# A change to a kernel

A Trainium2 kernel in Tile. Each change is traced through the code before it is run; then its result is given, and at the end why.

## The inputs

From the reference program:

~~~python
D_MODEL = 1024
BATCH = 1
SEQ = 256
DEPTH = 2
CHUNK = 64
Q_BLOCK = 128
SSD_HEADS = 8
SSD_HEAD_DIM = 64
SSD_WIDTH = SSD_HEADS * SSD_HEAD_DIM
SSD_GROUPS = 2
SSD_STATE = 128
SSD_CONV = 4
SSD_CHUNK = CHUNK
DIFF_HEADS = 4
DIFF_HEAD_DIM = 64
DIFF_V_DIM = 2 * DIFF_HEAD_DIM
DIFF_WIDTH = DIFF_HEADS * DIFF_V_DIM
ROT_DIM = DIFF_HEAD_DIM // 4
ROPE_THETA = 500000.0
MIX_WIDTH = SSD_WIDTH + DIFF_WIDTH
CONV_CH = SSD_WIDTH + 2 * SSD_GROUPS * SSD_STATE
QK_WIDTH = DIFF_HEADS * 2 * DIFF_HEAD_DIM
IN_SPLITS = (SSD_WIDTH, SSD_WIDTH + CONV_CH, SSD_WIDTH + CONV_CH + SSD_HEADS,
             SSD_WIDTH + CONV_CH + SSD_HEADS + QK_WIDTH,
             SSD_WIDTH + CONV_CH + SSD_HEADS + 2 * QK_WIDTH)
IN_COLS = SSD_WIDTH + CONV_CH + SSD_HEADS + 2 * QK_WIDTH + DIFF_WIDTH
D_FF = 2816
FFN_RES_WEIGHT = 0.5
DEEPNORM_ALPHA = (2 * DEPTH) ** 0.25
DEEPNORM_BETA = (8 * DEPTH) ** -0.25
N_SUB = 3
LN_EPS = 1e-5
~~~

The reference program's inputs, by name, type and shape:

~~~text
x: float32 [1, 256, 1024]
c: float32 [1, 1024]
positions: int32 [1, 256]
w_ada: float32 [2, 1024, 9216]
b_ada: float32 [2, 9216]
w_ffn_in: float32 [2, 2, 1024, 5632]
w_ffn_out: float32 [2, 2, 2816, 1024]
w_in: float32 [2, 1024, 3080]
conv_w: float32 [2, 4, 1024]
conv_b: float32 [2, 1024]
dt_bias: float32 [2, 8]
a_log: float32 [2, 8]
d_skip: float32 [2, 8]
ssd_norm_w: float32 [2, 512]
diff_lambda: float32 [2, 4, 64]
subln_w: float32 [2, 128]
w_out: float32 [2, 1024, 1024]
ln_g: float32 [2, 3, 1024]
ln_b: float32 [2, 3, 1024]
~~~

## The kernel

This version passes the check below. Parts that the changes do not touch are left out, as marked.

~~~python
import math
from contextlib import ExitStack
import numpy as np
import concourse.bass as bass
import concourse.tile as tile
from concourse import mybir
from concourse.masks import make_identity
from concourse._compat import with_exitstack
F32 = mybir.dt.float32
F32R = mybir.dt.float32r
BF16 = mybir.dt.bfloat16
I32 = mybir.dt.int32
AF = mybir.ActivationFunctionType
ALU = mybir.AluOpType
AX = mybir.AxisListType
PSUM = bass.MemoryType.PSUM
P = 128
D = 1024
KT = D // P
SEQ = 256
T = SEQ // P
DEPTH = 2
DFF = 2816
BC = 256
NB = DFF // BC
N_SUB = 3
ALPHA = (2 * DEPTH) ** 0.25
EPS = 1e-5
HEADS = 8
HD = 64
CHUNK = 64
ROPE_THETA = 500000.0
# ... lines 33 to 43 stand in the diff
    ctx: ExitStack,
    tc: tile.TileContext,
    x_in: bass.AP,
    c_in: bass.AP,
    positions: bass.AP,
    w_ada: bass.AP,
# ... lines 50 to 58 left out
    ssd_norm_w: bass.AP,
    diff_lambda: bass.AP,
    subln_w: bass.AP,
    w_out: bass.AP,
    ln_g: bass.AP,
    ln_b: bass.AP,
# ... lines 65 to 78 stand in the diff
        return wp.tile([P] + list(shape), dt, tag="w", name=name)
    def mps(name):
        return pms.tile([P, 512], F32, tag="ms", name=name)
# ... lines 82 to 88 stand in the diff
        PE.matmul(o, lhsT=lh, rhs=rh, start=first, stop=False)
        PE.matmul(o, lhsT=lh, rhs=rl, start=False, stop=False)
        PE.matmul(o, lhsT=ll, rhs=rh, start=False, stop=last)
    def split(src, hi, lo):
        S.copy(hi, src)
        V.tensor_tensor(lo, src, f(hi), op=ALU.subtract)
# ... lines 95 to 97 left out
    G.memset(ones, 1.0)
    tri = cp.tile([P, P], F32, name="tri")
    G.affine_select(out=tri, in_=ones, compare_op=ALU.is_ge, fill=0.0, base=0,
                    pattern=[[1, P]], channel_multiplier=-1)
    gtm = cp.tile([P, P], F32, name="gtm")
    G.affine_select(out=gtm, in_=ones, compare_op=ALU.is_gt, fill=0.0, base=0,
                    pattern=[[-1, P]], channel_multiplier=1)
    neghalf = cp.tile([P, 16], F32, name="neghalf")
    G.memset(neghalf, -0.5)
    xs = cp.tile([P, T, D], F32, name="xs")
    uH = cp.tile([P, T, KT, P], F32R, name="uH")
    uL = cp.tile([P, T, KT, P], F32R, name="uL")
    def rstd(ms, n, name):
        r = sm.tile([P, 16], F32, tag="rs", name=name)
        G.tensor_tensor(r[:, :n], ms, neghalf[:, :n], op=ALU.pow)
        return r
    items = []
    pos = {"load": 0, "hi": 0, "lo": 0}
    raws, tiles, done = {}, {}, {}
    late = []
    def plan(kind, key, src):
        done[kind, key] = 2 * len(items) + 2
        items.append((kind, key, src))
    def issue_loads(upto):
        while pos["load"] < min(upto, 2 * len(items)):
            n = pos["load"]
            i, h = divmod(n, 2)
            kind, key, src = items[i]
            half = src.rearrange("(h k p) c -> h p k c", h=2, p=P)[h]
            raw = rp.tile([P, 4, BC] if kind == "cols" else [P, 1, D], F32, tag="raw", name=f"raw_{key}_{h}")
            nc.sync.dma_start(raw, half)
# ... lines 129 to 131 left out
    G.affine_select(out=sel4, in_=ones[:, 0:4], compare_op=ALU.is_equal, fill=0.0, base=0,
                    pattern=[[-32, 4]], channel_multiplier=1)
    sel2 = cp.tile([P, 2], F32, name="sel2")
    G.tensor_tensor(sel2, sel4[:, 0:2], sel4[:, 2:4], op=ALU.add)
    sel = []
    for h in range(2):
        sl = cp.tile([P, P], F32, name=f"sel{h}")
        V.tensor_scalar(sl, ones, sel2[:, h:h + 1], None, op0=ALU.mult)
        sel.append(sl)
    def hi_step():
        n = pos["hi"]
        i, h = divmod(n, 2)
        kind, key, _ = items[i]
        if kind in ("ada", "adp"):
            return False
        issue_loads(n + 1)
        ht = wtile([4, BC] if kind == "cols" else [D], f"h{key}_{h}", F32R)
        lt = wtile([4, BC] if kind == "cols" else [D], f"l{key}_{h}", F32R)
        tiles.setdefault((kind, key), []).append((ht, lt))
        keep(S.copy(ht, raws[n]), "a")
        pos["hi"] += 1
        return True
    def hi(n):
        for _ in range(n):
            if pos["hi"] >= 2 * len(items) or pos["hi"] >= pos["load"] or not hi_step():
                return
    def step(n=1):
        for _ in range(n):
            k = pos["lo"]
            if k >= 2 * len(items):
                return
            i, h = divmod(k, 2)
            kind, key, _ = items[i]
            issue_loads(k + 1)
            if kind in ("ada", "adp"):
                pos["hi"] = max(pos["hi"], k + 1)
                (ada_step if kind == "ada" else adp_step)(key, raws.pop(k), h)
            else:
                if pos["hi"] <= k:
                    hi_step()
                ht, lt = tiles[kind, key][h]
# ... lines 173 to 188 stand in the diff
        upto(kind, key)
        return tiles.pop((kind, key))
    def flush():
        while late:
            late.pop(0)()
    cT = cp.tile([P, KT], F32, name="cT")
    cw = cp.tile([P, KT, 32], F32, name="cw")
    bcol = []
    def setup_cond():
        crow = tp.tile([KT, P], F32, tag="row8", name="crow", bufs=1)
        nc.sync.dma_start(crow, c_in.rearrange("o (k p) -> (o k) p", p=P))
        brs = []
        for l in range(DEPTH):
            br = tp.tile([72, P], F32, tag=f"brow{l}", name=f"br{l}", bufs=1)
            brs.append(br)
            nc.sync.dma_start(br, b_ada[l].rearrange("(r p) -> r p", p=P))
        nc.sync.dma_start(xs[:, 0, :], x_in[0, 0:P, :])
        issue_loads(AHEAD)
        nc.sync.dma_start(xs[:, 1, :], x_in[0, P:2 * P, :])
        pc = mps("pc")
        PE.transpose(pc[:, :KT], crow, ident[:KT, :KT])
        S.activation(cT, pc[:, :KT], AF.Silu)
        V.tensor_copy(cw, cT.unsqueeze(2).broadcast_to([P, KT, 32]))
        for l in range(DEPTH):
            pb = mps(f"pb{l}")
            PE.transpose(pb[:, :72], brs[l], ident[:72, :72])
            bt = cp.tile([P, 72], F32, name=f"bcol{l}")
            V.tensor_copy(bt, pb[:, :72])
            bcol.append(bt)
    mods, gates, adas = {}, {}, {}
    def plan_ada(l, ch, q, pe=False):
        plan("adp" if pe else "ada", (l, ch, q), w_ada[l, q * 256:(q + 1) * 256, ch * D:(ch + 1) * D])
# ... lines 221 to 224 left out
    def ada_step(key, raw, k):
        l, ch, q = key
        kt = 2 * q + k
        s, w = divmod(ch, 3)
        if kt == 0:
            adas[l, ch] = wtile([D], f"ada{l}_{ch}")
            if w == 2:
                G.memset(adas[l, ch], 0.0)
                nc.sync.dma_start(adas[l, ch][0:1, :], b_ada[l, ch * D:(ch + 1) * D].unsqueeze(0))
        acc = adas[l, ch]
        if kt == 0 and w < 2:
            keep(V.tensor_scalar(acc, raw, cT[:, 0:1], None, op0=ALU.mult), "v")
        else:
            keep(V.scalar_tensor_tensor(acc, raw, cT[:, kt:kt + 1], acc, op0=ALU.mult, op1=ALU.add), "v")
        if kt == KT - 1:
            late.append(lambda: ada_post(l, s, w, adas.pop((l, ch))))
    adp = {"free": None}
    def adp_step(key, raw, k):
        l, ch, q = key
        kt = 2 * q + k
        s, w = divmod(ch, 3)
        if kt == 0:
            if (l, s) == (0, 0):
# ... lines 248 to 254 stand in the diff
                gb = hp.tile([33, 512], F32, tag="hL", name=f"gb{l}_{ch}")
                adp["bias"] = gb
                for h in range(2):
                    c0 = ch * D + h * 512
                    nc.sync.dma_start(gb[32 * h:32 * h + 1, :], b_ada[l, c0:c0 + 512].unsqueeze(0))
        pa = adp[l, ch]
        for h in range(2):
            j = 32 * (2 * k + h)
            PE.matmul(pa[j:j + 32, :], lhsT=cw[:, kt, :], rhs=raw[:, h * 512:(h + 1) * 512],
                      start=(q == 0), stop=(q == 3), tile_position=(0, j))
        if kt == KT - 1:
            late.append(lambda: adp_post(l, s, w, adp.pop((l, ch))))
    def adp_post(l, s, w, pa):
        ch = 3 * s + w
        cpy = wtile([512], f"adc{l}_{ch}")
        S.copy(cpy, pa)
        if w == 2:
            adp["free"] = None
            gr = wtile([D], f"gate{l}_{s}")
            gates[l, s] = gr
            half = 1.0 if s == 1 else 0.5
            for h in range(2):
                pp = mps(f"pg{l}_{s}_{h}")
                PE.matmul(pp, lhsT=sel[h], rhs=cpy, start=True, stop=False)
                PE.matmul(pp, lhsT=ones[32 * h:32 * h + 1, :], rhs=adp["bias"][32 * h:32 * h + 1, :],
                          start=False, stop=True)
                V.tensor_scalar(gr[:, h * 512:(h + 1) * 512], pp, 1.0, half, op0=ALU.add, op1=ALU.mult)
            return
        pp = mps(f"pm{l}_{ch}")
        for k in range(4):
            PE.matmul(pp[:, k:8:4], lhsT=cpy[:, k * P:(k + 1) * P], rhs=sel2, start=True, stop=True)
        mod_cols(l, s, w, pp)
    def mod_cols(l, s, w, pp):
        ch = 3 * s + w
        if w == 0:
            mods[l, s] = sm.tile([P, 2, KT], F32, tag="mod", name=f"mod{l}_{s}", bufs=3)
        md = mods[l, s]
        bc = bcol[l][:, ch * KT:(ch + 1) * KT]
        if w == 0:
            V.tensor_tensor(md[:, 0, :], pp[:, :KT], bc, op=ALU.add)
        else:
            V.scalar_tensor_tensor(md[:, 1, :], pp[:, :KT], 1.0, bc, op0=ALU.add, op1=ALU.add)
    def ada_post(l, s, w, acc):
        ch = 3 * s + w
        if w == 2:
            gr = wtile([D], f"gate{l}_{s}")
            gates[l, s] = gr
            half = 1.0 if s == 1 else 0.5
            for h in range(2):
                pp = mps(f"pg{l}_{s}_{h}")
                PE.matmul(pp, lhsT=ones, rhs=acc[:, h * 512:(h + 1) * 512], start=True, stop=True)
                V.tensor_scalar(gr[:, h * 512:(h + 1) * 512], pp, 1.0, half, op0=ALU.add, op1=ALU.mult)
            return
        pr = mps(f"pr{l}_{ch}")
        for j in range(4):
            PE.matmul(pr[32 * j:32 * j + 32, 0:256], lhsT=ones[:, 0:32], rhs=acc[:, j * 256:(j + 1) * 256],
                      start=True, stop=True, tile_position=(0, 32 * j))
        cpy = wtile([256], f"adc{l}_{ch}")
        S.copy(cpy, pr[:, 0:256])
        pp = mps(f"pm{l}_{ch}")
        for k in range(2):
            PE.matmul(pp[:, k:8:2], lhsT=cpy[:, k * P:(k + 1) * P], rhs=sel4, start=True, stop=True)
        mod_cols(l, s, w, pp)
    HALF = (slice(0, 512), slice(512, 1024))
    junk = cp.tile([P, 512], BF16, name="junk")
    def neg_mean(total, name, other=None):
        m = sm.tile([P, 2], F32, tag="nm", name="nm" + name)
        if other is None:
            V.tensor_scalar(m[:, 0:1], total, -1.0 / (32 * D), None, op0=ALU.mult)
        else:
            V.tensor_scalar(m[:, 0:1], total, other, -1.0 / (32 * D), op0=ALU.add, op1=ALU.mult)
        V.tensor_scalar(m[:, 1:2], m[:, 0:1], 32.0, None, op0=ALU.mult)
        return m
# ... lines 328 to 375 stand in the diff
        for h in range(2):
            V.tensor_reduce(s1[:, h:h + 1], xs[:, t, HALF[h]], axis=AX.X, op=ALU.add)
# ... lines 378 to 384 stand in the diff
        lb = wtile([D], f"lb{l}_{s}")
        nc.sync.dma_start(lb, ln_b[l, s].partition_broadcast(P))
        slb = sm.tile([P, 1], F32, tag="slb", name=f"slb{l}_{s}", bufs=2)
        S.activation(lb, lb, AF.Identity, accum_out=slb)
        return lg, lb, slb
    def next_sub(l, s):
# ... lines 391 to 436 stand in the diff
            mm3(o, uH[:, t, kt, :], uL[:, t, kt, :], wh[:, kt % 4, :], wl[:, kt % 4, :], kt == 0, kt == KT - 1)
    def form_b(o, w, j):
        sl = slice(j * P, (j + 1) * P)
        for kt in range(KT):
            wh, wl = w[kt // 4]
            mm3(o, wh[:, kt % 4, sl], wl[:, kt % 4, sl], uH[:, :, kt, :], uL[:, :, kt, :], kt == 0, kt == KT - 1)
    class Ffn:
        def __init__(self, l, s, ada):
            self.l, self.s = l, s
            self.win, self.wout = w_ffn_in[l, s // 2], w_ffn_out[l, s // 2]
            self.nm = f"{l}{s}"
            self.wa, self.hts, self.wos, self.oa = {}, {}, {}, {}
            self.accs = [None, None]
            self.ada = list(ada)
# ... lines 451 to 453 left out
        def plan_out(self, b):
            plan("rows", f"o{self.nm}_{b}", self.wout[b * BC:(b + 1) * BC, :])
# ... lines 456 to 458 left out
        def plan_rest(self):
            n = NB - NA - 1
            for b in range(NA, NB):
# ... lines 462 to 472 left out
                self.mark = getattr(self, "mark", {})
                self.mark[b] = 2 * len(items)
            self.plan_out(NB - 1)
        def weights(self, b):
            return take("cols", f"g{self.nm}_{b}"), take("cols", f"u{self.nm}_{b}")
        def htile(self, b):
            self.hts[b] = (hp.tile([P, 2, SEQ], F32R, tag="hH", name=f"hH{self.nm}_{b}"),
                           hp.tile([P, 2, SEQ], F32R, tag="hL", name=f"hL{self.nm}_{b}"))
        def evac(self, o, name):
            sg = tp.tile([P, BC], F32, tag="sg", name="sg" + name)
            S.activation(sg, o[:, 0:BC], AF.Silu)
            hf = tp.tile([P, BC], F32, tag="hf", name="hf" + name)
            V.tensor_tensor(hf, o[:, BC:2 * BC], sg, op=ALU.mult)
            return hf
# ... lines 487 to 493 left out
        def evac_a(self, t, b):
            self.oa[t, b] = self.evac(self.oa[t, b], f"a{self.nm}_{t}{b}")
        def turn_a(self, t, b):
            hf = self.oa.pop((t, b))
            if t == 0:
                self.htile(b)
            hH, hL = self.hts[b]
            pt = mps(f"ph{self.nm}_{t}{b}")
            for j in range(2):
                PE.transpose(pt[:, j * P:(j + 1) * P], hf[:, j * P:(j + 1) * P], ident)
            ptv = pt[:, 0:BC].rearrange("p (j c) -> p j c", j=2)
            split(ptv, hH[:, :, t * P:(t + 1) * P], hL[:, :, t * P:(t + 1) * P])
# ... lines 506 to 513 stand in the diff
            if b not in self.wos:
                self.wos[b] = take("rows", f"o{self.nm}_{b}")
            hH, hL = self.hts[b]
            wh, wl = self.wos[b][j]
# ... lines 518 to 524 stand in the diff
            if b < NB - NDEF:
                self.out_mm(1, b, j)
        def rest(self, nxt):
            w0 = self.mark[NA]
            seq = [(1, b) for b in range(NA)]
            ev = [(0, b) for b in range(1, NA)] + seq
            prev = (0, 0)
            for i, (t, b) in enumerate(seq):
                self.mm_a(t, b)
                self.turn_a(*prev)
                self.evac_a(*ev[i])
                prev = ev[i]
                step((w0 - pos["lo"]) * (i + 1) // (len(seq) + 1))
                flush()
            for e in ev[len(seq):]:
                self.turn_a(*prev)
                self.evac_a(*e)
# ... lines 542 to 544 left out
            upto("rows", f"o{self.nm}_{0}")
# ... lines 546 to 548 left out
            rows = None
            for b in range(NA, NB):
                step(self.mark[b] - pos["lo"])
                w = self.weights(b)
                self.htile(b)
                if b == NB - 1:
                    rows = ln_rows(self.l, self.s)
                    target = done["rows", f"o{self.nm}_{b}"] + (PRE if nxt else 0)
                else:
                    target = self.mark[b + 1]
                for j in range(2):
                    step((target - pos["lo"] + 1 - j) // (2 - j))
                    o = gps(f"ob{self.nm}_{b}{j}")
                    form_b(o[:, 0:BC], w[0], j)
                    form_b(o[:, BC:2 * BC], w[1], j)
                    self.out_both(b - 1, j)
                    hf = self.evac(o, f"b{self.nm}_{b}{j}")
                    hH, hL = self.hts[b]
                    split(hf, hH[:, j, :], hL[:, j, :])
                    flush()
# ... lines 569 to 585 stand in the diff
    cs_t = cp.tile([P, T, 2, 8], F32, name="cs_t")
    lam_t = cp.tile([P, DEPTH], F32, name="lam_t")
    nega = cp.tile([P, DEPTH * HEADS], F32, name="nega")
    dtb = cp.tile([P, DEPTH * HEADS], F32, name="dtb")
    dsk = cp.tile([P, DEPTH * HEADS], F32, name="dsk")
    def setup_mixer():
        inv = np.float32(ROPE_THETA) ** (-np.arange(8, dtype=np.float32) * np.float32(2.0) / np.float32(16))
        posi = sm.tile([P, T], I32, tag="posi", name="posi", bufs=1)
        for t in range(T):
            nc.sync.dma_start(posi[:, t:t + 1], positions[0:1, t * P:(t + 1) * P].rearrange("o p -> p o"))
        posf = sm.tile([P, T], F32, tag="posf", name="posf", bufs=1)
        V.tensor_copy(posf, posi)
        ang = sm.tile([P, T, 8], F32, tag="ang", name="ang", bufs=1)
        for j in range(8):
            V.tensor_scalar(ang[:, :, j], posf, float(inv[j]), None, op0=ALU.mult)
        MAGIC = 12582912.0
        kk = sm.tile([P, T, 8], F32, tag="kk", name="kk", bufs=1)
        V.tensor_scalar(kk, ang, inv2pi, None, op0=ALU.mult)
        V.tensor_scalar(kk, kk, MAGIC, None, op0=ALU.add)
        V.tensor_scalar(kk, kk, MAGIC, None, op0=ALU.subtract)
        c1 = 6.28125
        c2 = float(np.float32(np.float32((2 * math.pi - c1) * 2 ** 20).astype(np.int32)) / 2 ** 20)
        c3 = 2 * math.pi - c1 - c2
        for cc in (c1, c2, c3):
            V.scalar_tensor_tensor(ang, kk, -cc, ang, op0=ALU.mult, op1=ALU.add)
        V.tensor_scalar(ang, ang, 3.1415925, -3.1415925, op0=ALU.min, op1=ALU.max)
        S.activation(cs_t[:, :, 1, :], ang, AF.Sin)
        sh = sm.tile([P, T, 8], F32, tag="sh", name="sh", bufs=1)
        S.activation(sh, ang, AF.Sin, scale=0.5)
        V.tensor_tensor(sh, sh, sh, op=ALU.mult)
        V.tensor_scalar(cs_t[:, :, 0, :], sh, -2.0, 1.0, op0=ALU.mult, op1=ALU.add)
        nc.sync.dma_start(nega, a_log.rearrange("l h -> (l h)").partition_broadcast(P))
        nc.sync.dma_start(dtb, dt_bias.rearrange("l h -> (l h)").partition_broadcast(P))
        nc.sync.dma_start(dsk, d_skip.rearrange("l h -> (l h)").partition_broadcast(P))
        lt = wtile([DEPTH * 2, 2, 64], "dl")
        nc.sync.dma_start(lt.rearrange("p a b d -> p (a b d)"),
                          diff_lambda.rearrange("l r d -> (l r d)").partition_broadcast(P))
        S.activation(nega, nega, AF.Exp)
        V.tensor_scalar(nega, nega, -1.0, None, op0=ALU.mult)
        V.tensor_scalar(dsk, dsk, 0.5, None, op0=ALU.mult)
        V.tensor_tensor(lt[:, :, 0, :], lt[:, :, 0, :], lt[:, :, 1, :], op=ALU.mult)
        le = sm.tile([P, DEPTH * 2], F32, tag="le", name="le", bufs=1)
        V.tensor_reduce(le, lt[:, :, 0, :], axis=AX.X, op=ALU.add)
        S.activation(le, le, AF.Exp)
        for l in range(DEPTH):
            li = 0.8 - 0.6 * math.exp(-0.3 * l)
            V.tensor_tensor(lam_t[:, l:l + 1], le[:, 2 * l + 1:2 * l + 2], le[:, 2 * l:2 * l + 1], op=ALU.subtract)
            V.tensor_scalar(lam_t[:, l:l + 1], lam_t[:, l:l + 1], li, None, op0=ALU.subtract)
    class Mixer:
        def __init__(self, l, ada):
            self.l, self.ada = l, ada
            self.win, self.wo2d = w_in[l], w_out[l]
            self.nm = f"x{l}"
            self.w, self.o = {}, {}
            self.qk = None
        def plan_cols(self, key, c0):
            plan("cols", key + self.nm, self.win[:, c0:c0 + BC])
        def plan(self):
            for i, c0 in enumerate((Q0, Q0 + BC, K0, K0 + BC)):
                self.plan_cols(f"qk{i}", c0)
        def plan_rest(self):
# ... lines 647 to 653 left out
            for q in (2, 3, 0, 1):
                plan("rows", f"w{q}{self.nm}", self.wo2d[q * 256:(q + 1) * 256, :])
# ... lines 656 to 660 left out
                    self.w[k] = take("cols", f"qk{k}{self.nm}")
                form_a(o[:, j * BC:(j + 1) * BC], t, self.w[k])
            self.o[i, t] = o
        def evac(self, i, t):
            S.copy(self.qk[i][:, t, :], self.o.pop((i, t)))
        def start(self):
# ... lines 667 to 674 stand in the diff
        l, qk, nm = mx_.l, mx_.qk, mx_.nm
        s = 1
        win = w_in[l]
        lam_init = 0.8 - 0.6 * math.exp(-0.3 * l)
        cvr = tp.tile([40, P], F32, tag="cvr", name="cvr" + nm, bufs=1)
        nc.sync.dma_start(cvr[0:32, :], conv_w[l].rearrange("i (c p) -> (i c) p", p=P))
        nc.sync.dma_start(cvr[32:40, :], conv_b[l].rearrange("(c p) -> c p", p=P))
        wdt = sm.tile([P, KT, HEADS], F32, tag="wdt", name="wdt" + nm, bufs=1)
        nc.sync.dma_start(wdt, win[:, DT0:DT0 + HEADS].rearrange("(k p) c -> p k c", p=P))
        snw = tp.tile([P, 512], F32, tag="snw", name="snw" + nm, bufs=1)
        nc.sync.dma_start(snw, ssd_norm_w[l].partition_broadcast(P))
        sbw = tp.tile([P, P], F32, tag="sbw", name="sbw" + nm, bufs=1)
        nc.sync.dma_start(sbw, subln_w[l].partition_broadcast(P))
        qkT = [wtile([4, SEQ], f"qkT{nm}_{i}") for i in range(2)]
        qT, kT = qkT
        def rope(i, t):
            qv = qk[i][:, t, :].rearrange("p (m d) -> p m d", m=8)
            tr = sm.tile([P, 4, 8, 8], F32, tag="rope", name=f"rope{nm}_{i}{t}", bufs=1)
# ... lines 693 to 699 left out
            V.tensor_tensor(t1, tr[:, 0], tr[:, 1], op=ALU.subtract)
            V.tensor_tensor(t2, tr[:, 2], tr[:, 3], op=ALU.add)
        def turn_qk(i, t):
            pt = mps(f"pqk{nm}_{i}{t}")
            for p_ in range(4):
                PE.transpose(pt[:, p_ * P:(p_ + 1) * P], qk[i][:, t, p_ * P:(p_ + 1) * P], ident)
            S.copy(qkT[i][:, :, t * P:(t + 1) * P], pt.rearrange("p (a b) -> p a b", a=4))
        xcx = wtile([4, SEQ], "xcx" + nm)
        xcb = wtile([4, SEQ], "xcb" + nm)
        cv = sm.tile([P, 5, 8], F32, tag="cv", name="cv" + nm, bufs=1)
# ... lines 710 to 738 left out
        def sx(name):
            return sm.tile(bcs, F32, tag="sx", name=name + nm, bufs=6)
        def dt_mm():
# ... lines 742 to 755 left out
            S.activation(de, da, AF.Exp, scale=-1.0)
            return dx, de
        def dt_finish(dx, de):
            dd = sx("dd")
            V.tensor_scalar(dd, de, 2.0, None, op0=ALU.add)
# ... lines 761 to 766 left out
            for n in (15, 13, 11, 9, 7, 5, 3):
                V.scalar_tensor_tensor(dd, dd, 1.0 / n, dz2, op0=ALU.add, op1=ALU.mult)
            V.scalar_tensor_tensor(dd, dd, 1.0, dz, op0=ALU.add, op1=ALU.mult)
            V.tensor_scalar(dx, dx, 0.0, None, op0=ALU.max)
            V.scalar_tensor_tensor(dt, dd, 2.0, dx, op0=ALU.mult, op1=ALU.add)
# ... lines 772 to 774 left out
        def tok_mm(n, t):
# ... lines 776 to 780 left out
            if t == T - 1:
# ... lines 782 to 784 left out
        def kept(i, name):
            return hp.tile([P, 512], F32, tag="hL" if i else "hH", name=name + nm)
        def brief(name):
            return tp.tile([P, 512], F32, tag="u", name=name + nm)
        def yc(t, half):
            if (t, half) not in ycat:
                ycat[t, half] = kept(half, f"yc{t}{half}")
            return ycat[t, half]
        at = {}
# ... lines 794 to 807 stand in the diff
            scv = at[t]
            pr = [wtile([4, nk], f"pr{nm}_{t}{j}") for j in range(2)]
# ... lines 810 to 820 stand in the diff
            pr, ssum = at[t]
            V.reciprocal(ssum, ssum)
            V.tensor_scalar(ssum[:, 4:8], ssum[:, 4:8], lam_t[:, l:l + 1], None, op0=ALU.mult)
            for h in range(4):
                V.tensor_scalar(pr[1][:, h, :], pr[1][:, h, :], ssum[:, 4 + h:5 + h], None, op0=ALU.mult)
                V.scalar_tensor_tensor(pr[0][:, h, :], pr[0][:, h, :], ssum[:, h:h + 1], pr[1][:, h, :],
                                       op0=ALU.mult, op1=ALU.add)
            at[t] = pr[0]
        def turn_a(t):
            aT = wtile([T, 4, P], f"aT{nm}_{t}")
            for kt in range(t + 1):
                pt = mps(f"paT{nm}_{t}{kt}")
                for h in range(4):
                    PE.transpose(pt[:, h * P:(h + 1) * P], at[t][:, h, kt * P:(kt + 1) * P], ident)
                S.copy(aT[:, kt], pt.rearrange("p (h k) -> p h k", h=4))
            at[t] = aT
        def av(t, vt):
            aT = at.pop(t)
            po = mps(f"po{nm}_{t}")
            for h in range(4):
                for kt in range(t + 1):
                    PE.matmul(po[:, h * P:(h + 1) * P], lhsT=aT[:, kt, h, :], rhs=vt[kt][:, h * P:(h + 1) * P],
                              start=(kt == 0), stop=(kt == t))
            sq = brief(f"sqo{t}")
            so = sm.tile([P, 4], F32, tag="so", name=f"so{nm}_{t}")
            for h in range(4):
                S.activation(sq[:, h * P:(h + 1) * P], po[:, h * P:(h + 1) * P], AF.Square, accum_out=so[:, h:h + 1])
            V.tensor_scalar(so, so, 1.0 / P, EPS, op0=ALU.mult, op1=ALU.add)
            r = rstd(so, 4, f"ro{nm}_{t}")
# ... lines 850 to 854 left out
        ecs = sm.tile([P, 16], F32, tag="ecs", name="ecs" + nm, bufs=1)
# ... lines 856 to 877 left out
        def turn_x(t):
            pt = mps(f"pxs{nm}_{t}")
# ... lines 880 to 914 left out
        def y_mm(t):
            mt = ssd.pop(t)
            pd = mps(f"pd{nm}_{t}")
            for h in range(HEADS):
                PE.matmul(pd[:, h * HD:(h + 1) * HD], lhsT=mt[:, h, :], rhs=xd[:, t, h * HD:(h + 1) * HD],
                          start=True, stop=True)
            yvt.append(kept(t, f"yv{t}"))
            V.tensor_tensor(yvt[t], pd, xk[:, t, :], op=ALU.add)
        def gate_z(t):
            o = zv.pop(("z", t))
            yv = yvt[t]
            zt = brief(f"zt{t}")
            S.activation(zt, o, AF.Tanh, scale=0.5)
            V.scalar_tensor_tensor(zt, zt, 1.0, o, op0=ALU.add, op1=ALU.mult)
            V.tensor_tensor(yv, yv, zt, op=ALU.mult)
            sy = sm.tile([P, 2], F32, tag="sy", name=f"sy{nm}_{t}")
            for g in range(2):
                gs = slice(g * 256, (g + 1) * 256)
                S.activation(zt[:, gs], yv[:, gs], AF.Square, accum_out=sy[:, g:g + 1])
            V.tensor_scalar(sy, sy, 0.25 / 256.0, EPS, op0=ALU.mult, op1=ALU.add)
            r = rstd(sy, 2, f"ry{nm}_{t}")
# ... lines 936 to 939 left out
        def to_feature(t, half):
            y = yc(t, half)
            pt = mps(f"py{nm}_{t}{half}")
            for k in range(4):
                PE.transpose(pt[:, k * P:(k + 1) * P], y[:, k * P:(k + 1) * P], ident)
            split(pt.rearrange("p (k c) -> p k c", k=4), uH[:, t, 4 * half:4 * half + 4, :],
                  uL[:, t, 4 * half:4 * half + 4, :])
        wo = {}
        accs = {}
        def proj(t, half):
            if t not in accs:
                accs[t] = aps(f"acc{nm}_{t}")
            for k in range(4 * half, 4 * half + 4):
                if k // 2 not in wo:
                    wo[k // 2] = take("rows", f"w{k // 2}{nm}")
# ... lines 955 to 961 stand in the diff
        mx_.proj(0, 1)
        pcv = mps("pcv" + nm)
        PE.transpose(pcv[:, :40], cvr, ident[:40, :40])
        V.tensor_copy(cv.rearrange("p a b -> p (a b)"), pcv[:, :40])
        V.tensor_scalar(snw, snw, 0.5, None, op0=ALU.mult)
        V.tensor_scalar(sbw, sbw, 1.0 - lam_init, None, op0=ALU.mult)
        split(wdt, wdh, wdl)
        rope(0, 0)
        mx_.evac(1, 0)
        turn_qk(0, 0)
        step(2)
# ... lines 973 to 976 left out
        mx_.evac(0, 1)
        rope(0, 1)
        step(2)
        dtp = dt_mm()
        mx_.evac(1, 1)
# ... lines 982 to 986 left out
        step(2)
# ... lines 988 to 991 left out
        step(2)
# ... lines 993 to 997 left out
        step(2)
# ... lines 999 to 1008 left out
        vt = [kept(t, f"vt{t}") for t in range(T)]
        seg_pre(1)
        seg_mul(0)
        step(2)
        combine(1)
        S.copy(vt[0], zv.pop(("v", 0)))
        turn_x(0)
        step(2)
# ... lines 1017 to 1023 left out
        S.copy(vt[1], zv.pop(("v", 1)))
# ... lines 1025 to 1028 left out
        upto("rows", f"w2{nm}")
# ... lines 1030 to 1033 left out
        upto("rows", f"w3{nm}")
        tok_mm("z", 1)
        to_feature(0, 0)
        upto("rows", f"w0{nm}")
        proj(0, 1)
        upto("rows", f"w1{nm}")
        proj(0, 0)
        rows = ln_rows(l, s)
        gate_z(1)
        to_feature(1, 1)
        to_feature(1, 0)
        proj(1, 1)
# ... lines 1046 to 1054 stand in the diff
        g = [plan_gate(l, s) for s in range(N_SUB)]
        last = l + 1 == DEPTH
        subs += [Ffn(l, 0, m[1] + (g[0] + m[2] if l == 0 else m[2])), Mixer(l, g[1]),
                 Ffn(l, 2, g[2] + ([] if last else plan_mod(l + 1, 0) + plan_gate(l + 1, 0)))]
    for a in plan_mod(0, 0):
        plan_ada(*a, pe=True)
    n0 = 2 * len(items)
    for sub in subs:
# ... lines 1063 to 1076 stand in the diff
        'dt_bias', 'a_log', 'd_skip', 'ssd_norm_w', 'diff_lambda', 'subln_w', 'w_out', 'ln_g', 'ln_b']
_OUTS = [((1, 256, 1024), 'float32')]
def kernel(**inputs):
    import numpy as _np
    import concourse.bacc as _bacc
    import concourse.tile as _tile
# ... lines 1083 to 1085 left out
    arrays, args = {}, []
    for name in _INS:
        a = _np.ascontiguousarray(inputs[name])
        arrays[f"in_{name}_dram"] = a
        args.append(nc.dram_tensor(f"in_{name}_dram", a.shape, _mybir.dt.from_np(a.dtype), kind="ExternalInput").ap())
    for i, (shape, dtype) in enumerate(_OUTS):
        dt = _mybir.dt.from_np(_np.dtype(dtype))
        args.append(nc.dram_tensor(f"out_{i}_dram", shape, dt, kind="ExternalOutput").ap())
    with _tile.TileContext(nc) as tc:
        kernel_body(tc, *args)
# ... lines 1096 to 1098 left out
~~~

## The check

Each version is built for the chip and then run in the instruction-level simulator with its race detector on. The run must end, and the outputs must be finite and agree with the reference within bounds. A version can fail by a data race, a semaphore race, a deadlock, NaN or inf, wrong values, a read of memory that it has not written, or a refusal by the build. The simulator fills memory that was never written with NaN and refuses most reads of bytes that still belong to an earlier tile. Tile gives a tile its slot at its first write; tiles of one tag take their slots in the order in which the code first writes them, while other ready work may be reordered; a deadlock over slots is found when the kernel is built.

## Change 1, to the kernel above

~~~diff
--- before.py
+++ after.py
@@ -33,11 +33,12 @@
 Z0, X0, DT0, Q0, K0, V0 = 0, 512, 1536, 1544, 2056, 2568
 NA = 2
 NDEF = 4
-NW = 27
-NRAW = 8
-AHEAD = 8
+NW = 26
+NRAW = 9
+AHEAD = 9
 DIRECT = False
 PRE = 4
+EARLY = 3
 LAG = 1
 @with_exitstack
 def kernel_body(
@@ -65,14 +66,25 @@
     out: bass.AP,
 ):
     nc = tc.nc
-    V, S, G, PE = nc.vector, nc.scalar, nc.gpsimd, nc.tensor
+    G, PE = nc.gpsimd, nc.tensor
+    class Queue:
+        strict = False
+        def __init__(self, engine):
+            self.engine = engine
+        def __getattr__(self, op):
+            emit = getattr(self.engine, op)
+            def run(*args, **kwargs):
+                ins = emit(*args, **kwargs)
+                return tc.keep_in_program_order(ins) if Queue.strict else ins
+            return run
+    V, S = Queue(nc.vector), Queue(nc.scalar)
     cp = ctx.enter_context(tc.tile_pool(name="cp", bufs=1))
     wp = ctx.enter_context(tc.tile_pool(name="wp", bufs=NW))
     rp = ctx.enter_context(tc.tile_pool(name="rp", bufs=NRAW))
     hp = ctx.enter_context(tc.tile_pool(name="hp", bufs=NDEF + LAG))
     tp = ctx.enter_context(tc.tile_pool(name="tp", bufs=2))
     sm = ctx.enter_context(tc.tile_pool(name="sm", bufs=3))
-    pacc = ctx.enter_context(tc.tile_pool(name="pacc", bufs=2, space=PSUM))
+    pacc = ctx.enter_context(tc.tile_pool(name="pacc", bufs=4, space=PSUM))
     pgu = ctx.enter_context(tc.tile_pool(name="pgu", bufs=2, space=PSUM))
     pms = ctx.enter_context(tc.tile_pool(name="pms", bufs=2, space=PSUM))
     def wtile(shape, name, dt=F32):
@@ -82,7 +94,7 @@
     def gps(name):
         return pgu.tile([P, 512], F32, tag="gu", name=name)
     def aps(name):
-        return pacc.tile([P, D], F32, tag="acc", name=name)
+        return [pacc.tile([P, 512], F32, tag="acc", name=f"{name}_{h}") for h in range(2)]
     def f(ap):
         return ap.bitcast(F32)
     def mm3(o, lh, ll, rh, rl, first, last):
@@ -173,16 +185,12 @@
                 keep(V.tensor_tensor(lt, raws.pop(k), f(ht), op=ALU.subtract), "v")
             pos["lo"] += 1
             issue_loads(k + 1 + AHEAD)
-    behind = {}
-    def mark(v=None, a=None):
-        if v is not None:
-            behind["v"] = v.ins.name
-        if a is not None:
-            behind["a"] = a.ins.name
+    stream = {}
+    def order(ins, name):
+        tc.add_manual_dep(ins.ins, name, mybir.DependencyInfo(
+            mybir.DependencyClass.NoSync, mybir.DependencyReason.SCHED_ONLY), reason="order of issue")
     def keep(ins, e):
-        if e in behind:
-            tc.add_manual_dep(ins.ins, behind[e], mybir.DependencyInfo(
-                mybir.DependencyClass.NoSync, mybir.DependencyReason.DATA), reason="order of issue")
+        stream[e] = ins.ins.name
     def upto(kind, key):
         step(done[kind, key] - pos["lo"])
     def take(kind, key):
@@ -248,7 +256,7 @@
                 adp[l, ch] = gps(f"adp{l}_{ch}")
             elif adp["free"] is None:
                 two = aps(f"adp{l}_{ch}")
-                adp[l, ch], adp["free"] = two[:, 0:512], two[:, 512:1024]
+                adp[l, ch], adp["free"] = two
             else:
                 adp[l, ch], adp["free"] = adp["free"], None
             if w == 2:
@@ -328,48 +336,47 @@
     def sum_sq(src, m, name):
         ss = sm.tile([P, 2], F32, tag="css", name="ss" + name)
         for h in range(2):
-            mark(a=S.activation(junk, src[:, HALF[h]], AF.Square, bias=m[:, 0:1], scale=1.0 / 32,
-                                accum_out=ss[:, h:h + 1]))
+            S.activation(junk, src[:, HALF[h]], AF.Square, bias=m[:, 0:1], scale=1.0 / 32,
+                                accum_out=ss[:, h:h + 1])
         return ss
     def rstd_of(ss, name):
         ve = sm.tile([P, 1], F32, tag="ve", name="ve" + name)
         V.tensor_scalar(ve, ss[:, 0:1], ss[:, 1:2], EPS, op0=ALU.add, op1=ALU.add)
         return rstd(ve, 1, "r" + name)
-    def standardise(l, s, t, m, ss, gap, turn):
-        nm = f"m{l}_{s}_{t}"
-        r = rstd_of(ss, nm)
-        gap(3)
+    def turn_norm(l, s, t, m, r, turn):
         pts = []
         for h in range(2):
-            xn = tp.tile([P, 512], F32, tag="u", name=f"xn{nm}_{h}")
-            mark(V.tensor_scalar(xn, xs[:, t, HALF[h]], m[:, 1:2], r[:, 0:1], op0=ALU.add, op1=ALU.mult))
+            xn = tp.tile([P, 512], F32, tag="u", name=f"xn{l}_{s}_{t}_{h}")
+            V.tensor_scalar(xn, xs[:, t, HALF[h]], m[:, 1:2], r[:, 0:1], op0=ALU.add, op1=ALU.mult)
             pt = turn(h)
             pts.append(pt)
             for k in range(4):
                 PE.transpose(pt[:, k * P:(k + 1) * P], xn[:, k * P:(k + 1) * P], ident)
         return pts
-    def modulate(l, s, t, pts, gap):
+    def modulate(l, s, t, pts, follow=()):
         md = mods[l, s]
-        nm = f"m{l}_{s}_{t}"
-        gap(4)
+        follow = dict(follow)
+        def late_as(ins, e):
+            if e in follow:
+                order(ins, follow.pop(e))
+        us = []
         for h in range(2):
-            u = tp.tile([P, 4, P], F32, tag="u", name=f"u{nm}_{h}")
-            uh, ul = uH[:, t, 4 * h:4 * h + 4, :], uL[:, t, 4 * h:4 * h + 4, :]
+            u = tp.tile([P, 4, P], F32, tag="u", name=f"um{l}_{s}_{t}_{h}")
+            uh = uH[:, t, 4 * h:4 * h + 4, :]
             for k in range(4):
                 kk = 4 * h + k
                 src = pts[h][:, k * P:(k + 1) * P]
-                if DIRECT or k < 2:
-                    i = S.activation(uh[:, k, :] if DIRECT else u[:, k, :], src, AF.Identity,
-                                     bias=md[:, 0, kk:kk + 1], scale=md[:, 1, kk:kk + 1])
-                    if DIRECT:
-                        mark(a=i)
-                if DIRECT or k >= 2:
-                    V.tensor_scalar(u[:, k, :], src, md[:, 1, kk:kk + 1], md[:, 0, kk:kk + 1],
-                                    op0=ALU.mult, op1=ALU.add)
-            if not DIRECT:
-                mark(a=S.copy(uh, u))
-            mark(V.tensor_tensor(ul, u, f(uh), op=ALU.subtract))
-            gap(5 + h)
+                if k < 2:
+                    late_as(S.activation(u[:, k, :], src, AF.Identity,
+                                         bias=md[:, 0, kk:kk + 1], scale=md[:, 1, kk:kk + 1]), "a")
+                else:
+                    late_as(V.tensor_scalar(u[:, k, :], src, md[:, 1, kk:kk + 1], md[:, 0, kk:kk + 1],
+                                            op0=ALU.mult, op1=ALU.add), "v")
+            S.copy(uh, u)
+            us.append((u, uh))
+            if h:
+                yield
+            V.tensor_tensor(uL[:, t, 4 * h:4 * h + 4, :], u, f(uh), op=ALU.subtract)
     def first_stats(t):
         nm = f"i{t}"
         s1 = sm.tile([P, 2], F32, tag="s1", name="s1" + nm)
@@ -378,7 +385,7 @@
         m = neg_mean(s1[:, 0:1], nm, s1[:, 1:2])
         two = aps("pt" + nm)
         ss = sum_sq(xs[:, t, :], m, nm)
-        return standardise(0, 0, t, m, ss, gaps({}), lambda h: two[:, HALF[h]])
+        return turn_norm(0, 0, t, m, rstd_of(ss, nm), lambda h: two[h])
     def ln_rows(l, s):
         lg = wtile([D], f"lg{l}_{s}")
         nc.sync.dma_start(lg, ln_g[l, s].partition_broadcast(P))
@@ -391,46 +398,85 @@
         if s < N_SUB - 1:
             return l, s + 1
         return (l + 1, 0) if l < DEPTH - 1 else None
-    def finish(l, s, t, acc, rows, gap):
+    def finish(l, s, t, acc, rows):
         lg, lb, slb = rows
         nm = f"p{l}_{s}_{t}"
         x = xs[:, t, :]
-        gap(0)
         s1 = sm.tile([P, 2], F32, tag="s1", name="s1" + nm)
         for h in range(2):
             hs = HALF[h]
-            V.tensor_tensor(acc[:, hs], acc[:, hs], gates[l, s][:, hs], op=ALU.mult)
-            mark(V.scalar_tensor_tensor(x[:, hs], x[:, hs], ALPHA, acc[:, hs], op0=ALU.mult, op1=ALU.add,
-                                        accum_out=s1[:, h:h + 1]))
+            V.tensor_tensor(acc[h], acc[h], gates[l, s][:, hs], op=ALU.mult)
+            yield "gate"
+            V.scalar_tensor_tensor(x[:, hs], x[:, hs], ALPHA, acc[h], op0=ALU.mult, op1=ALU.add,
+                                   accum_out=s1[:, h:h + 1])
         m = neg_mean(s1[:, 0:1], nm, s1[:, 1:2])
+        yield "mean"
         ss = sum_sq(x, m, nm)
-        sq = sm.tile([P, 1], F32, tag="sq1", name="sq" + nm)
-        mark(V.scalar_tensor_tensor(acc, x, m[:, 1:2], lg, op0=ALU.add, op1=ALU.mult, accum_out=sq))
+        sq = sm.tile([P, 3], F32, tag="sq1", name="sq" + nm)
+        for h, hs in enumerate(HALF):
+            V.scalar_tensor_tensor(acc[h], x[:, hs], m[:, 1:2], lg[:, hs], op0=ALU.add, op1=ALU.mult,
+                                   accum_out=sq[:, h:h + 1])
         r = rstd_of(ss, nm)
-        gap(1)
+        V.tensor_tensor(sq[:, 2:3], sq[:, 0:1], sq[:, 1:2], op=ALU.add)
+        yield "rstd"
         nx = next_sub(l, s)
         if nx is None:
-            for hs in HALF:
-                V.scalar_tensor_tensor(x[:, hs], acc[:, hs], r[:, 0:1], lb[:, hs], op0=ALU.mult, op1=ALU.add)
+            for h, hs in enumerate(HALF):
+                V.scalar_tensor_tensor(x[:, hs], acc[h], r[:, 0:1], lb[:, hs], op0=ALU.mult, op1=ALU.add)
                 nc.sync.dma_start(out[0, t * P:(t + 1) * P, hs], x[:, hs])
             return
         n2 = sm.tile([P, 1], F32, tag="n2", name="n2" + nm)
-        V.tensor_scalar(n2, sq, r[:, 0:1], slb[:, 0:1], op0=ALU.mult, op1=ALU.add)
+        V.tensor_scalar(n2, sq[:, 2:3], r[:, 0:1], slb[:, 0:1], op0=ALU.mult, op1=ALU.add)
+        V.scalar_tensor_tensor(x[:, HALF[0]], acc[0], r[:, 0:1], lb[:, HALF[0]], op0=ALU.mult, op1=ALU.add)
         m = neg_mean(n2, "q" + nm)
-        for hs in HALF:
-            mark(V.scalar_tensor_tensor(x[:, hs], acc[:, hs], r[:, 0:1], lb[:, hs], op0=ALU.mult, op1=ALU.add))
+        V.scalar_tensor_tensor(x[:, HALF[1]], acc[1], r[:, 0:1], lb[:, HALF[1]], op0=ALU.mult, op1=ALU.add)
         ss = sum_sq(x, m, "q" + nm)
-        gap(2)
-        pts = standardise(nx[0], nx[1], t, m, ss, gap, lambda h: mps(f"pt{nm}_{h}"))
-        modulate(nx[0], nx[1], t, pts, gap)
-    def gaps(table):
-        def gap(i):
-            for fn in table.get(i, ()):
-                fn()
-        return gap
-    H1 = lambda: hi(1)
-    H2 = lambda: hi(2)
-    ST = lambda: step(1)
+        yield "squares"
+        r = rstd_of(ss, "m" + nm)
+        yield "rstd2"
+        pts = turn_norm(*nx, t, m, r, lambda h: mps(f"pt{nm}_{h}"))
+        yield "turn"
+        for _ in modulate(*nx, t, pts):
+            yield "half"
+    def advance(chain, stage=None):
+        for at in chain:
+            if at == stage:
+                return
+    def cross(l, s, accs, rows, nxt):
+        c0, c1 = [finish(l, s, t, accs[t], rows) for t in range(T)]
+        Queue.strict = True
+        if nxt is None:
+            advance(c0, "rstd")
+            advance(c1, "mean")
+            advance(c0)
+            advance(c1)
+            return
+        advance(c0, "mean")
+        hi(2)
+        advance(c0, "rstd")
+        step(1)
+        hi(1)
+        advance(c0, "squares")
+        step(1)
+        hi(1)
+        advance(c0, "rstd2")
+        advance(c0, "turn")
+        advance(c1, "gate")
+        advance(c0)
+        advance(c1, "gate")
+        nxt.start()
+        advance(c1, "mean")
+        hi(1)
+        advance(c1, "rstd")
+        step(1)
+        hi(1)
+        advance(c1, "squares")
+        step(1)
+        nxt.evac0()
+        advance(c1, "rstd2")
+        advance(c1, "turn")
+        advance(c1)
+        Queue.strict = False
     def form_a(o, t, w):
         for kt in range(KT):
             wh, wl = w[kt // 4]
@@ -506,8 +552,8 @@
         def start(self):
             for b in range(NA):
                 self.mm_a(0, b)
-        def gap1(self):
-            return {1: [H1], 2: [lambda: self.evac_a(0, 0)], 3: [ST], 4: [ST]}
+        def evac0(self):
+            self.evac_a(0, 0)
         def out_mm(self, t, b, j, halves=(0, 1)):
             if self.accs[t] is None:
                 self.accs[t] = aps(f"acc{self.nm}_{t}")
@@ -518,7 +564,7 @@
             tk = slice(t * P, (t + 1) * P)
             for h in halves:
                 cs = slice(h * 512, (h + 1) * 512)
-                mm3(self.accs[t][:, cs], hH[:, j, tk], hL[:, j, tk], wh[:, cs], wl[:, cs],
+                mm3(self.accs[t][h], hH[:, j, tk], hL[:, j, tk], wh[:, cs], wl[:, cs],
                     b == 0 and j == 0, b == NB - 1 and j == 1)
         def out_both(self, b, j):
             self.out_mm(0, b, j)
@@ -569,17 +615,13 @@
             for h in range(2):
                 for j in range(2):
                     self.out_mm(0, NB - 1, j, (h,))
+            for b in range(NB - NDEF, NB - 1):
+                for j in range(2):
+                    self.out_mm(1, b, j)
             for h in range(2):
-                for b in range(NB - NDEF, NB):
-                    for j in range(2):
-                        self.out_mm(1, b, j, (h,))
-            if nxt is None:
-                for t in range(T):
-                    finish(self.l, self.s, t, self.accs[t], rows, gaps({}))
-                return
-            finish(self.l, self.s, 0, self.accs[0], rows, gaps({0: [H2], 1: [H1], 2: [ST], 3: [ST], 4: [ST], 5: [ST]}))
-            nxt.start()
-            finish(self.l, self.s, 1, self.accs[1], rows, gaps(nxt.gap1()))
+                for j in range(2):
+                    self.out_mm(1, NB - 1, j, (h,))
+            cross(self.l, self.s, self.accs, rows, nxt)
     fold = cp.tile([16, HEADS], F32, name="fold")
     V.tensor_tensor(fold, ident[0:16, 0:8], ident[0:16, 8:16], op=ALU.add)
     inv2pi = 1.0 / (2.0 * math.pi)
@@ -667,8 +709,8 @@
             self.qk = [wtile([T, 512], f"qk{self.nm}_{i}") for i in range(2)]
             for i in range(2):
                 self.proj(i, 0)
-        def gap1(self):
-            return {1: [H1], 2: [lambda: self.evac(0, 0)], 3: [ST], 4: [ST]}
+        def evac0(self):
+            self.evac(0, 0)
         def rest(self, nxt):
             mixer(self, nxt)
     def mixer(mx_, nxt):
@@ -794,14 +836,14 @@
         def scores_mm(t):
             nk = (t + 1) * P
             if t == 0:
-                sc = aps(f"sc{nm}_0").rearrange("p (j h k) -> p j h k", j=2, h=4)
-                scv = [sc[:, 0], sc[:, 1]]
+                scv = [[b.rearrange("p (h k) -> p h k", h=4)] for b in aps(f"sc{nm}_0")]
             else:
-                scv = [aps(f"sc{nm}_1{j}").rearrange("p (h k) -> p h k", h=4) for j in range(2)]
+                scv = [[b.rearrange("p (h k) -> p h k", h=2) for b in aps(f"sc{nm}_1{j}")] for j in range(2)]
             at[t] = scv
+            n = 4 // len(scv[0])
             for j in range(2):
                 for h in range(4):
-                    PE.matmul(scv[j][:, h, :], lhsT=qT[64 * j:64 * j + 64, h, t * P:(t + 1) * P],
+                    PE.matmul(scv[j][h // n][:, h % n, :], lhsT=qT[64 * j:64 * j + 64, h, t * P:(t + 1) * P],
                               rhs=kT[64 * j:64 * j + 64, h, 0:nk], start=True, stop=True)
         def softmax(t):
             nk = (t + 1) * P
@@ -810,11 +852,13 @@
             mx = sm.tile([P, 8], F32, tag="mx", name=f"mx{nm}_{t}", bufs=2)
             ssum = sm.tile([P, 8], F32, tag="ss", name=f"ss{nm}_{t}", bufs=2)
             for j in range(2):
-                V.memset(scv[j][0:CHUNK, :, nk - CHUNK:nk], -1e30)
-                V.tensor_reduce(mx[:, 4 * j:4 * j + 4], scv[j], axis=AX.X, op=ALU.max)
+                n = 4 // len(scv[j])
+                for i, b in enumerate(scv[j]):
+                    V.memset(b[0:CHUNK, :, nk - CHUNK:nk], -1e30)
+                    V.tensor_reduce(mx[:, 4 * j + n * i:4 * j + n * (i + 1)], b, axis=AX.X, op=ALU.max)
                 V.tensor_scalar(mx[:, 4 * j:4 * j + 4], mx[:, 4 * j:4 * j + 4], -0.125, None, op0=ALU.mult)
                 for h in range(4):
-                    S.activation(pr[j][:, h, :], scv[j][:, h, :], AF.Exp, bias=mx[:, 4 * j + h:4 * j + h + 1],
+                    S.activation(pr[j][:, h, :], scv[j][h // n][:, h % n, :], AF.Exp, bias=mx[:, 4 * j + h:4 * j + h + 1],
                                  scale=0.125, accum_out=ssum[:, 4 * j + h:4 * j + h + 1])
             at[t] = pr, ssum
         def combine(t):
@@ -955,7 +999,7 @@
                 wh, wl = wo[k // 2][k % 2]
                 for h in range(2):
                     cs = slice(h * 512, (h + 1) * 512)
-                    mm3(accs[t][:, cs], uH[:, t, k, :], uL[:, t, k, :], wh[:, cs], wl[:, cs],
+                    mm3(accs[t][h], uH[:, t, k, :], uL[:, t, k, :], wh[:, cs], wl[:, cs],
                         half == 1 and k == 4, half == 0 and k == 3)
         def cols(n):
             upto("cols", n + nm)
@@ -1046,9 +1090,7 @@
         proj(1, 0)
         step(4)
         flush()
-        finish(l, s, 0, accs[0], rows, gaps({0: [H2], 1: [H1], 2: [ST], 3: [ST], 4: [ST], 5: [ST]}))
-        nxt.start()
-        finish(l, s, 1, accs[1], rows, gaps(nxt.gap1()))
+        cross(l, s, accs, rows, nxt)
     subs = []
     for l in range(DEPTH):
         m = [plan_mod(l, s) for s in range(N_SUB)]
@@ -1063,14 +1105,15 @@
         sub.plan()
         sub.plan_rest()
     setup_cond()
+    setup_mixer()
     pts = [first_stats(t) for t in range(T)]
     step(n0)
     flush()
-    setup_mixer()
-    hi(2)
-    modulate(0, 0, 0, pts[0], gaps({}))
+    advance(modulate(0, 0, 0, pts[0]))
+    step(EARLY)
+    advance(modulate(0, 0, 1, pts[1], stream))
     subs[0].start()
-    modulate(0, 0, 1, pts[1], gaps({5: [lambda: subs[0].evac_a(0, 0)]}))
+    subs[0].evac_a(0, 0)
     for i, sub in enumerate(subs):
         sub.rest(subs[i + 1] if i + 1 < len(subs) else None)
 _INS = ['x', 'c', 'positions', 'w_ada', 'b_ada', 'w_ffn_in', 'w_ffn_out', 'w_in', 'conv_w', 'conv_b',
~~~

### Trace

1. Hunks in order.
- Constants: `NW` 27→26 (tag "w"), `NRAW` and `AHEAD` 8→9 (tag "raw"), new `EARLY = 3`.
- `V`, `S` wrapped in `Queue`; program order kept while `Queue.strict`.
- `pacc` bufs 2→4; `aps` returns two [P,512] tiles, tag "acc".
- `mark`/`behind` removed; `keep` records `stream[e]`; `order` adds a NoSync edge.
- `adp_step` unpacks `two`.
- `standardise`→`turn_norm`; `modulate` and `finish` become generators; `sq` is [P,3]; `cross` interleaves both chains (tags "acc", "ms", "u", "s1", "nm", "css", "rs").
- `out_mm`, `proj`, `scores_mm`, `softmax` index the halves; the FFN tail is reordered.
- Prologue: `setup_mixer` earlier, `hi(2)` dropped, `step(EARLY)`, `start` after the second `modulate`.

2. Space. PSUM: 4+2+2 = 8 banks, before 2×2+2+2 = 8. A "w" slot is [4,256] fp32 = 4096 B, a "raw" slot also 4096 B; minus one, plus one, net 0. `sq` grows from 4 to 12 B per partition.

3. Generators. `modulate` yields only at `h == 1`, between `S.copy(uh, u)` and the `uL` subtract. Is that subtract still emitted? `advance(chain)` with `stage=None` compares `at == stage`. On `finish` chains the yields are strings, so `advance(c0)` and `advance(c1)` run to the end, subtract included.

4. The same call in the prologue: `advance(modulate(0, 0, 0, pts[0]))`. Here `modulate` is driven directly, and its `yield` is bare, so `at` is `None`. `None == None` holds and `advance` returns. Trip h=0: `if h:` is false, `uL[:, 0, 0:4, :]` is written. Trip h=1: `uH[:, 0, 4:8, :]` is written, then the yield, then the return. The generator is held by no name and is never resumed. `uL[:, 0, 4:8, :]` is not written. `advance(modulate(0, 0, 1, pts[1], stream))` leaves `uL[:, 1, 4:8, :]` in the same state.

5. Who else writes those bytes first? `uL = cp.tile([P, T, KT, P], F32R, name="uL")` has no memset among the printed lines. The other printed writers are `to_feature` in the mixer and `modulate` under `finish`, both after the first FFN. The first reader: `subs[0].start()` → `self.mm_a(0, b)`. The body of `mm_a` is left out (lines 487 to 493). The printed readers in the first FFN are `form_a`, `mm3(o, uH[:, t, kt, :], uL[:, t, kt, :], ...)` for `kt in range(KT)`, and `form_b` with `uL[:, :, kt, :]`, called in `Ffn.rest` from b = 2. In `form_a`, `ll = uL[:, t, kt, :]` is the lhsT of the third matmul. kt = 0..3 read written bytes; kt = 4 reads free offset (0·8+4)·128·4 = 2048 B onward, unwritten. In `form_b` kt = 4 reads both t. So the read is certain in the first FFN on any schedule.

6. What does that read give? `uL` lives in `cp`, bufs=1, with its own tag, alive for the whole kernel; no earlier tile of the tag held the slot, and all pools are opened together on `ctx`. The bytes were never written by anything, so they hold the NaN fill. Two outcomes are open: the read is refused, or NaN enters the gu accumulation, then Silu, `hH`/`hL`, `accs`, `xs`, and the output. The refusal is described for bytes of an earlier tile; these are part of a tile whose other parts are written. An access-pattern read of never-written bytes is still by definition a read of unwritten memory, and it comes before any NaN result.

7. Can the build fail earlier? The unread or unwritten pieces: `u` for h=1 is read by `S.copy`, so it is released. `two[h]` tiles from `first_stats`: t=0 takes acc slots 1–2, t=1 slots 3–4, freed by the two `modulate` reads. `step(n0)` uses `gps` for (0,0). `step(EARLY)` walks the first FFN items (the `plan` body is left out); "cols" items need only "w" and "raw". `order(ins, stream["a"])` points a later instruction at an earlier one; the hi copy and lo subtract do not depend on `modulate(…1…)`, so no cycle forms.

8. Tag "u" (2 slots) in `cross`: `xn` h0, h1, freed by the transposes; then `um` h0, h1, freed by the subtracts. `advance(c1, "gate")` sits between and writes only `acc[0]`. Tag "ms" (2 slots): c0's `pt` tiles are freed by c0's `modulate`, before c1's `turn`. Tag "nm" (3 slots): c0 mean, c0 q, c1 mean, c1 q; the first is last read at c0 "rstd". Tag "rs": c0 r, c0 r2, c1 r, c1 r2; the first is freed at c0 "squares". No wait on a later instruction.

9. c1 stages: the first `advance(c1, "gate")` emits the h=0 multiply; the second emits x half 0 and the h=1 multiply; "mean" emits x half 1, then `neg_mean` on both `s1` columns. Arithmetic: `sq[:, 2:3] = sq0 + sq1` is written before `n2` reads it, equal to the old whole-row sum. `neg_mean(n2)` moved after a write of x half 0 and reads only `n2`.

10. "acc" slots inside an FFN: `accs[0]`, `accs[1]` take four tiles. `adp["free"]` now is an unwritten tile until used. With w == 2, `adp["free"] = None` may drop a tile never written; a tile gets its slot at first write, so it holds none. How the build treats it is not printed.

11. Scores. t=0: `scv[j] = [b]`, n=4, `[0][:, h, :]` of 128 columns. t=1: two tiles per j, n=2, 256 columns = nk; head 3 → `[1][:, 1, :]`. Row groups 0 and 64 write different tiles, hence different banks. `mx` columns for j=1, i=1, n=2: 6:8, matching heads 2, 3. FFN tail: per half, b = 7..9 then 10; start at (0,0), stop at (10, j=1), each on its own bank.

12. Strict order and `NW` 26. `keep_in_program_order` fixes V and S order within `cross`; program order is a valid order provided slots suffice. The live count of "w" depends on plan lines left out, so a slot deadlock at build cannot be counted; it stays possible. On the last sublayer `Queue.strict` remains true, with nothing emitted afterwards.

13. Weighing. Certain on every schedule: the bare `yield` stops both prologue `advance` calls, and `uL[:, :, 4:8, :]` is read by PE at kt = 4 in the first FFN without a writer. Possible and earlier: a build deadlock on "w" or a refusal over a dropped tile, neither shown by printed lines. The forecast is a failure at that read, reported as a read of memory never written; NaN spreading to the output is the close second reading of the same fault.

Verdict before the run: it reads memory that it has not written, or goes out of bounds (chance of passing: 2 in 100).

### Result

The version read memory that it had not written, or went out of bounds.

~~~text
RuntimeError: Attempt to read data for sbuf tensor uL_97 (id: 13) accessed memory that's uninitialized
~~~

## Trying a fix

Step 4 found this: `uL_97` is the tile `uL`, whose `[:, t, 4:8, :]` stays unwritten because the bare `yield` matches `stage=None` in `advance`. A full advance must ignore yielded values; mending that comparison cures both prologue calls and any later bare yield.

~~~diff
--- before.py
+++ after.py
@@ -441,5 +441,5 @@
     def advance(chain, stage=None):
         for at in chain:
-            if at == stage:
+            if stage is not None and at == stage:
                 return
     def cross(l, s, accs, rows, nxt):
~~~

Both prologue chains now run to exhaustion before `subs[0].start()`, so all of `uL` is written before kt = 4 is read. Named stages stop as before. The build already passed, so a slot deadlock is unlikely: the patch adds only two subtracts, which hold the last "u" tiles a little longer, and no tile. The remaining risk is a fault later in the run, such as the strict order in `cross` or values after the first FFN. Chance of passing: 88 in 100.

The patched version passed the check.

The pass confirms that the two prologue subtracts were the missing writers and that nothing they hid fails this check; the patched version was not run on a chip. The patch cures the fault: it emits the low parts, adds no order beyond what they need and gives up no part of the change. The feared faults in `cross` or the later values did not appear. The printed code shows no other place that needs mending.

## Why change 1 failed

The rule comes from the message: an ordinary matmul's read of unwritten SBUF bytes is refused, even where other parts of the tile are written. Before the change `modulate` was a plain function, so each call emitted the subtract for both halves. A chip would be harmed too (not run): the code shows the matmuls taking whatever those bytes hold in place of the low parts, as `ll` in `form_a` and as `rl` in `form_b`.

The trace in hindsight. Steps 4 and 5 decided the case and hold: step 4 found the bytes left unwritten, and step 5 found that the first FFN reads them before any other printed writer. The first reader named in step 5 rests on the left-out `mm_a` body, but the read in `form_b` is printed. Step 6 left refusal against NaN open and chose by definition rather than by a known rule; the message settles it as a refusal. Steps 7 and 12 rested on left-out plan lines, step 10 on unprinted build behaviour. The run reached the simulator, so neither a slot deadlock on "w" at `NW = 26` nor a refusal by the build over a dropped `adp["free"]` tile occurred. The patched version keeps those lines and passes, and the trace named no second fault.

To carry over. When a change turns an emitting function into a generator, compare each yielded value with the driver's stop value at every call site, defaults included, and check that the instructions after any `yield` at which the driver stops are still emitted before their tile is read.
